# A change to a kernel

A Trainium2 kernel in Tile. Each change is traced through the code before it is run; then its result is given, and at the end why.

## The inputs

From the reference program:

~~~python
D_MODEL = 1024
BATCH = 1
SEQ = 1024
DEPTH = 1
DEC_BATCH = 8
DEC_SEQ = 8
PAST_LEN = 8192
PAGE_SIZE = 128
N_MEM = 256
D_A = 384
D_B = 384
N_XHEADS = 4
XHEAD_DIM = 64
D_X = N_XHEADS * XHEAD_DIM
D_MIX = D_A + D_B + D_X
CONV_A = 3
CONV_B = 31
SPLIT_SIZES = (D_A, D_A, D_A, D_A, D_B, D_B, D_B, D_X, D_X)
D_IN = 4 * D_A + 3 * D_B + 2 * D_X
EPS = 1e-6
kernel_name = "hybrid_shortconv_conformer_memxattn_step"
_first_inputs = setup_inputs
_narrow_inputs = setup_inputs
~~~

The reference program's inputs, by name, type and shape:

~~~text
x_prompt: float32 [1, 1024, 1024]
x_sample: float32 [8, 8, 1024]
state_conv_a: float32 [1, 8, 2, 384]
state_conv_b: float32 [1, 8, 30, 384]
cache_mem_k: float32 [1, 8, 256, 4, 64]
cache_mem_v: float32 [1, 8, 256, 4, 64]
mem_prompt: float32 [1, 256, 1024]
g_norm: float32 [1, 1024]
w_in: float32 [1, 1024, 3200]
w_conv_a: float32 [1, 3, 384]
b_conv_a: float32 [1, 384]
w_conv_b: float32 [1, 31, 384]
b_conv_b: float32 [1, 384]
ln_g: float32 [1, 384]
ln_b: float32 [1, 384]
w_out: float32 [1, 1024, 1024]
g_mem: float32 [1, 1024]
w_mem_k: float32 [1, 1024, 256]
w_mem_v: float32 [1, 1024, 256]
g_final: float32 [1024]
~~~

## The kernel

This version passes the check below.

~~~python
from collections import deque
from contextlib import ExitStack
import concourse.bass as bass
import concourse.tile as tile
from concourse import mybir
from concourse._compat import with_exitstack
from concourse.masks import make_identity
F32 = mybir.dt.float32
F32R = mybir.dt.float32r
AF = mybir.ActivationFunctionType
ALU = mybir.AluOpType
AX = mybir.AxisListType
D = 1024
KT = 8
SEQ = 1024
NB = 8
NS = 64
NT = SEQ + NS
NMEM = 256
EPS = 1e-6
SCALE = 0.125
NBIG = 45
A0, A1, A2, A3, A4, A5 = 2, 9, 5, 3, 3, 1
S0, S1, S2, S3 = 4, 7, 6, 2
L0, L1, L2 = 1, 3, 2
T1, T2, T3 = 2, 2, 3
TAPPRI = 100
WARM = 8
HEAD = [(0, 256), (256, 384), (640, 448)]
REST = [(0, 384), (384, 384), (768, 320)]
NHEAD = 4
RAW = 640
@with_exitstack
def hybrid_trunk_kernel(
    ctx: ExitStack,
    tc: tile.TileContext,
    x_prompt, x_sample, state_conv_a, state_conv_b, cache_mem_k, cache_mem_v, mem_prompt,
    g_norm, w_in, w_conv_a, b_conv_a, w_conv_b, b_conv_b, ln_g, ln_b, w_out, g_mem,
    w_mem_k, w_mem_v, g_final,
    y_prompt, y_sample, nca_p, ncb_p, nmk, nmv, nca_s, ncb_s,
):
    nc = tc.nc
    S, G, T = nc.scalar, nc.gpsimd, nc.tensor
    last_v = [None]
    class Vector:
        def __getattr__(self, op):
            f = getattr(nc.vector, op)
            def call(*a, **k):
                r = f(*a, **k)
                last_v[0] = r.ins
                return r
            return call
    V = Vector()
    cst = ctx.enter_context(tc.tile_pool(name="cst", bufs=1))
    sml = ctx.enter_context(tc.tile_pool(name="sml", bufs=3))
    big = ctx.enter_context(tc.tile_pool(name="big", bufs=NBIG))
    mmp = ctx.enter_context(tc.tile_pool(name="mmp", bufs=4, space=bass.MemoryType.PSUM))
    sdp = ctx.enter_context(tc.tile_pool(name="sdp", bufs=4, space=bass.MemoryType.PSUM))
    uid = [0]
    def nm(s):
        uid[0] += 1
        return f"{s}_{uid[0]}"
    def B(s, dt=F32, cols=NT):
        return big.tile([128, cols], dt, tag="b", name=nm(s))
    def SD():
        return sdp.tile([128, 512], F32, tag="s", name=nm("sd"))
    def MM():
        return mmp.tile([128, 512], F32, tag="m", name=nm("mm"))
    def SM(s, cols):
        return sml.tile([128, cols], F32, tag=f"{s}{cols}", name=nm(s))
    pe_t, dve_t = [0.0], [0.0]
    steps, taps = deque(), deque()
    def mm(out, lhsT, rhs, start, stop, cost):
        T.matmul(out, lhsT, rhs, start=start, stop=stop)
        pe_t[0] += cost
    def mm3(out, lhs, rhs, n, first, last):
        mm(out, lhs[0], rhs[0], first, last, max(n / 2.4, 107))
    def tr(out, in_, n):
        T.transpose(out, in_, ident[:n, :n])
        pe_t[0] += 107
    def dv(ns):
        dve_t[0] += ns
    def run_taps(n):
        if not taps:
            return
        anchor = last_v[0]
        with tc.issue_after(anchor), tc.high_priority(offset=-TAPPRI):
            for _ in range(min(n, len(taps))):
                taps.popleft()()
    def taps_per(n):
        return 3 if n < NHEAD else T1 if n < 11 else T2 if n < 13 else T3
    def side():
        if steps:
            f = steps.popleft()
            if f is not None:
                f()
    def mk(f, *a):
        return lambda: f(*a)
    def flush_steps():
        while steps:
            side()
    epst = cst.tile([128, 1], F32, name="epst")
    warm = cst.tile([128, 1], F32, name="warm")
    ident = cst.tile([128, 128], F32, name="ident")
    identr = cst.tile([128, 128], F32R, name="identr")
    graw = cst.tile([8, 128], F32, name="graw")
    gT = cst.tile([128, 16], F32, name="gT")
    prm = [cst.tile([128, 54], F32, name=f"prm{j}") for j in range(3)]
    u_s = [cst.tile([128, 334], F32, name=f"us{j}") for j in range(3)]
    s_s = [cst.tile([128, 82], F32, name=f"ss{j}") for j in range(3)]
    qblk = cst.tile([128, 2, NB, 32], F32, name="qblk")
    gf = [None]
    def rstd_chain(ss, n, mean_n, rows=128):
        y = SM("y", n)
        S.activation(y[:rows], ss, AF.Sqrt, bias=epst[:rows], scale=1.0 / mean_n)
        v = SM("v", n)
        V.tensor_scalar(v[:rows], ss, 1.0 / mean_n, EPS, ALU.mult, ALU.add)
        y0 = SM("y0", n)
        V.reciprocal(y0[:rows], y[:rows])
        t = SM("t", n)
        V.tensor_tensor(t[:rows], y0[:rows], v[:rows], ALU.mult)
        t2 = SM("t2", n)
        V.tensor_tensor(t2[:rows], t[:rows], y0[:rows], ALU.mult)
        t3 = SM("t3", n)
        V.tensor_scalar(t3[:rows], t2[:rows], -0.5, 1.5, ALU.mult, ALU.add)
        dv(800)
        return y0, t3
    hh = [None] * KT
    hl = [None] * KT
    xt = [None] * 9
    xrows = [128] * 8 + [64]
    xcols = [i * 128 for i in range(9)]
    groups = [[0, 1], [2, 3, 4], [5, 6, 7, 8]]
    def x_src(i):
        return x_prompt[0, i * 128:(i + 1) * 128, :] if i < 8 else x_sample.rearrange("b t d -> (b t) d")
    def x_load(i):
        xt[i] = xt[i] or B("x", cols=D)
        if xrows[i] < 128:
            G.memset(xt[i][xrows[i]:], 0.0)
        nc.sync.dma_start(xt[i][:xrows[i]], x_src(i))
    class Norm:
        def __init__(self, ts, rows):
            self.ts, self.rows, self.n = ts, rows, len(ts)
            self.ss = SM("ss", self.n)
            if min(rows) < 128:
                G.memset(self.ss, 1.0)
        def square(self, i):
            r = self.rows[i]
            junk = B("junk", cols=D)
            S.activation(junk[:r], self.ts[i][:r], AF.Square, accum_out=self.ss[:r, i:i + 1])
        def square_v(self, i):
            junk = B("junk", cols=D)
            V.tensor_tensor_reduce(
                junk, self.ts[i], self.ts[i], 1.0, 0.0, ALU.mult, ALU.add, self.ss[:, i:i + 1]
            )
            dv(1130)
        def chain(self):
            self.y0, self.t3 = rstd_chain(self.ss, self.n, D)
        def factor(self):
            self.f = SM("f", self.n)
            V.tensor_tensor(self.f, self.y0, self.t3, ALU.mult)
        def scale_act(self, i):
            r, t = self.rows[i], self.ts[i]
            S.activation(t[:r], t[:r], AF.Copy, scale=self.f[:r, i:i + 1])
        def scale(self, i, eng=None):
            r, t = self.rows[i], self.ts[i]
            (eng or V).tensor_scalar(t[:r], t[:r], self.y0[:r, i:i + 1], self.t3[:r, i:i + 1], ALU.mult, ALU.mult)
            if eng is None:
                dv(660)
    def x_half(i, h, q):
        if h == 0:
            xt[i] = B("x", cols=D)
        q.dma_start(xt[i][:, h * 512:h * 512 + 512], x_src(i)[:, h * 512:h * 512 + 512])
    def rescale(k):
        a, b = hh[k][:, :RAW], hl[k][:, :RAW]
        t = B("t", cols=RAW)
        V.tensor_tensor(t, a.bitcast(F32), b.bitcast(F32), ALU.add)
        V.tensor_tensor(t, t, rrow[0], ALU.mult)
        S.copy(a, t)
        V.tensor_sub(b, t, a.bitcast(F32))
        dv(1900)
    def gm_T():
        ps = SD()
        T.transpose(ps[:, 0:8], graw, ident[:8, :8])
        V.tensor_copy(gT[:, 8:16], ps[:, 0:8])
    def x_T(c, k):
        x_ev(c, k, x_tr(c, k))
    def x_tr(c, k):
        off, n = HEAD[c]
        ps = SD()
        for i in groups[c]:
            o = xcols[i] - off
            tr(ps[:, o:o + 128], xt[i][:, k * 128:(k + 1) * 128], 128)
        return ps
    def x_ev(c, k, ps):
        x_ev_hi(c, k, ps)
        x_ev_lo(c, k, ps)
    def x_ev_hi(c, k, ps):
        off, n = HEAD[c]
        S.activation(hh[k][:, off:off + n], ps[:, :n], AF.Copy, scale=gT[:, k:k + 1])
    def x_ev_lo(c, k, ps):
        off, n = HEAD[c]
        V.scalar_tensor_tensor(
            hl[k][:, off:off + n], ps[:, :n], gT[:, k:k + 1],
            hh[k][:, off:off + n].bitcast(F32), ALU.mult, ALU.subtract,
        )
        dv(n / 0.96 + 130)
    order = (
        [("a", 0, 12), ("a", 1, 13), ("a", 2, 14), ("g", 0, 15)]
        + [("cg", 0, 3), ("v", 0, 6), ("bg", 0, 0), ("g", 1, 16), ("g", 2, 17)]
        + [("q", 0, 21), ("q", 1, 22)]
        + [(t, j, b + j) for j in (1, 2) for t, b in (("cg", 3), ("v", 6), ("bg", 0))]
        + [("zA", j, 9 + j) for j in range(3)]
        + [("zX", j, 23 + j) for j in range(2)]
        + [("zB", j, 18 + j) for j in range(3)]
    )
    NCT = len(order)
    raw, whi, wlo = {}, {}, {}
    hrw, hwh, hwl = [None] * 4, [None] * 4, [None] * 4
    def hsl(k):
        return slice((k % 2) * 512, (k % 2) * 512 + 512)
    def hw_load(k, q=nc.sync):
        if k % 2 == 0:
            hrw[k // 2] = B("wr", cols=D)
        c0 = order[0][2] * 128
        q.dma_start(hrw[k // 2][:, hsl(k)], w_in[0, k * 128:(k + 1) * 128, c0:c0 + 512])
    def hw_hi(k, copy):
        if k % 2 == 0:
            hwh[k // 2] = B("wh", F32R, D)
            hwl[k // 2] = B("wl", F32R, D)
        c0 = (k % 2) * 512
        for a in (range(c0, c0 + 512, 256) if k == 0 else ()):
            copy(hwh[0][:, a:a + 256], hrw[0][:, a:a + 256])
        if k:
            copy(hwh[k // 2][:, hsl(k)], hrw[k // 2][:, hsl(k)])
    def hw_lo(k):
        V.tensor_sub(hwl[k // 2][:, hsl(k)], hrw[k // 2][:, hsl(k)], hwh[k // 2][:, hsl(k)].bitcast(F32))
        dv(602)
    def w_block(n, k, lo):
        if n < NHEAD:
            o = (k % 2) * 512 + n * 128
            return (hwl if lo else hwh)[k // 2][:, o:o + 128]
        return (wlo if lo else whi)[n][:, k * 128:(k + 1) * 128]
    def w_load(n):
        if n >= NCT:
            return
        c0 = order[n][2] * 128
        raw[n] = B("wr", cols=D)
        nc.sync.dma_start(
            raw[n].rearrange("p (k c) -> p k c", k=KT),
            w_in[0, :, c0:c0 + 128].rearrange("(k p) c -> p k c", p=128),
        )
    def split(dst_hi, dst_lo, src, a, b):
        S.copy(dst_hi[:, a:b], src[:, a:b])
        V.tensor_sub(dst_lo[:, a:b], src[:, a:b], dst_hi[:, a:b].bitcast(F32))
        dv((b - a) / 0.96 + 69)
    def w_hi(n, copy):
        whi[n] = B("wh", F32R, D)
        wlo[n] = B("wl", F32R, D)
        for a in (0, 512):
            copy(whi[n][:, a:a + 512], raw[n][:, a:a + 512])
    def w_lo(n):
        for a in (0, 512):
            V.tensor_sub(wlo[n][:, a:a + 512], raw[n][:, a:a + 512], whi[n][:, a:a + 512].bitcast(F32))
            dv(602)
    def w_split(n, half):
        if n >= NCT:
            return
        if half == 0:
            whi[n] = B("wh", F32R, D)
            wlo[n] = B("wl", F32R, D)
        split(whi[n], wlo[n], raw[n], half * 512, half * 512 + 512)
    u_p = [None] * 3
    accB = [None] * 3
    W31, WA, BB, BA, LG, LB = 16, 47, 50, 51, 52, 53
    def tb(ap):
        return ap.rearrange("p (b t) -> p t b", b=NB)
    def queue_taps(j):
        w = prm[j][:, W31:W31 + 31]
        def tap(k):
            if k == 0:
                accB[j] = B("accB")
            acc = accB[j][:, :SEQ]
            src = u_p[j][:, k:k + SEQ]
            if k == 0:
                V.tensor_scalar(acc, src, w[:, 0:1], prm[j][:, BB:BB + 1], ALU.mult, ALU.add)
            else:
                V.scalar_tensor_tensor(acc, src, w[:, k:k + 1], acc, ALU.mult, ALU.add)
            dv(1200)
        reds = []
        def products(k0, nk):
            pr = B("prod", cols=D)
            p3 = pr[:, :nk * NS].rearrange("p (k i) -> p k i", i=NS)
            for k in range(nk):
                src = u_s[j][:, (k0 + k) * NB:(k0 + k) * NB + NS]
                S.activation(p3[:, k, :], src, AF.Copy, scale=w[:, k0 + k:k0 + k + 1])
            r = sml.tile([128, NS], F32, tag="red", name=nm("red"), bufs=2)
            V.reduce_sum(r, pr[:, :nk * NS].rearrange("p (k i) -> p i k", i=NS), axis=AX.X)
            dv(1000)
            reds.append(r)
        def total():
            V.scalar_tensor_tensor(
                tb(accB[j][:, SEQ:]), reds[0].rearrange("p (t b) -> p t b", b=NB), prm[j][:, BB:BB + 1],
                reds[1].rearrange("p (t b) -> p t b", b=NB), ALU.add, ALU.add,
            )
            dv(200)
        for k in range(31):
            taps.append(mk(tap, k))
            if k == 10:
                taps.append(mk(products, 0, 16))
            if k == 20:
                taps.append(mk(products, 16, 15))
        taps.append(total)
    sig = [None] * 3
    s_p = [None] * 3
    cgt = [None]
    tA = [None] * 3
    Q = [None] * 4
    aO = [None] * 2
    mh, ml = [None] * KT, [None] * KT
    ms = [None]
    def chunks(n):
        return HEAD if n < NHEAD else REST
    def pieces(ch):
        off, n = ch
        np_ = min(off + n, SEQ) - off
        return off, n, np_, n - np_
    rawc, rrow = [False], [None]
    def take(dst, ps, off, n):
        if rawc[0]:
            V.tensor_tensor(dst, ps[:, :n], rrow[0][:, off:off + n], ALU.mult)
            dv(n / 0.96 + 70)
        else:
            S.copy(dst, ps[:, :n])
    def us_new(j):
        return u_s[j][:, 240:304].rearrange("p (t b) -> p t b", b=NB)
    def ev_a(c, ps, j):
        off, n, p, s = pieces(c)
        if c[0] == 0:
            u_p[j] = B("u")
            G.memset(u_p[j][:, 0:30], 0.0)
        take(u_p[j][:, 30 + off:30 + off + p], ps, off, p)
        if s:
            S.copy(us_new(j), tb(ps[:, p:n]))
    def ev_g(c, ps, j):
        off, n, p, s = pieces(c)
        if c[0] == 0:
            sig[j] = B("sig")
        if j == 0:
            take(sig[j][:, off:off + n], ps, off, n)
            if s:
                S.activation(sig[0], sig[0], AF.Sigmoid)
                V.tensor_tensor(u_p[0][:, 30:30 + SEQ], u_p[0][:, 30:30 + SEQ], sig[0][:, :SEQ], ALU.mult)
                dv(1140)
        else:
            S.activation(sig[j][:, off:off + n], ps[:, :n], AF.Sigmoid)
            u = u_p[j][:, 30 + off:30 + off + p]
            V.tensor_tensor(u, u, sig[j][:, off:off + p], ALU.mult)
            dv(p / 0.96 + 70)
        if s:
            V.tensor_tensor(us_new(j), us_new(j), tb(sig[j][:, SEQ:NT]), ALU.mult)
            V.tensor_copy(u_s[j][:, 304:334], u_p[j][:, SEQ:SEQ + 30])
            dv(250)
            queue_taps(j)
    def ev_q(c, ps, j):
        off, n, p, s = pieces(c)
        if c[0] == 0:
            for i in range(2):
                Q[2 * j + i] = B("Q", F32R, SEQ)
        qs = [(Q[2 * j + i], slice(64 * i, 64 * i + 64), slice(64 - 64 * i, 128 - 64 * i)) for i in range(2)]
        for i, (q, a, b) in enumerate(qs):
            S.copy(q[a, off:off + p], ps[a, :p])
            if s:
                h = 2 * j + i
                S.copy(qblk[a, j, :, h * 8:h * 8 + 8], ps[a, p:n].rearrange("p (b t) -> p b t", b=NB))
        for q, a, b in qs:
            V.tensor_sub(q[b, off:off + p], ps[a, :p], q[a, off:off + p].bitcast(F32))
            dv(p / 0.96 + 70)
    def ev_cg(c, ps, j):
        off, n, _, _ = pieces(c)
        if cgt[0] is None or (c[0] == 0 and j):
            cgt[0] = B("cg")
        take(cgt[0][:, off:off + n], ps, off, n)
    def ev_v(c, ps, j):
        off, n, p, s = pieces(c)
        if c[0] == 0:
            s_p[j] = B("s")
            G.memset(s_p[j][:, 0:2], 0.0)
        V.tensor_tensor(s_p[j][:, 2 + off:2 + off + p], ps[:, :p], cgt[0][:, off:off + p], ALU.mult)
        dv(p / 0.96 + 70)
        if s:
            V.tensor_tensor(
                s_s[j][:, 16:80].rearrange("p (t b) -> p t b", b=NB),
                tb(ps[:, p:n]), tb(cgt[0][:, SEQ:NT]), ALU.mult,
            )
            V.tensor_copy(s_s[j][:, 80:82], s_p[j][:, SEQ:SEQ + 2])
            conv_a(j)
    def conv_a(j):
        if True:
            tA[j] = B("tA")
            ws = [prm[j][:, WA + k:WA + k + 1] for k in range(3)]
            b = prm[j][:, BA:BA + 1]
            o, os_ = tA[j][:, :SEQ], tb(tA[j][:, SEQ:])
            def ssl(k):
                return s_s[j][:, k * NB:k * NB + NS].rearrange("p (t b) -> p t b", b=NB)
            V.tensor_scalar(o, s_p[j][:, 0:SEQ], ws[0], b, ALU.mult, ALU.add)
            V.tensor_scalar(os_, ssl(0), ws[0], b, ALU.mult, ALU.add)
            for k in (1, 2):
                V.scalar_tensor_tensor(o, s_p[j][:, k:k + SEQ], ws[k], o, ALU.mult, ALU.add)
                V.scalar_tensor_tensor(os_, ssl(k), ws[k], os_, ALU.mult, ALU.add)
            dv(4000)
    def ev_bg(c, ps, j):
        off, n, _, _ = pieces(c)
        V.tensor_tensor(tA[j][:, off:off + n], ps[:, :n], tA[j][:, off:off + n], ALU.mult)
        dv(n / 0.96 + 70)
    sz = [None]
    def ev_z(c, ps, kk, src):
        off, n, p, s = pieces(c)
        if c[0] == 0:
            sz[0] = B("sz")
            mh[kk] = B("mh", F32R, SEQ)
            ml[kk] = B("ml", F32R, SEQ)
        m = src[:, off:off + n]
        S.activation(sz[0][:, off:off + n], ps[:, :n], AF.Silu)
        V.tensor_tensor(m, sz[0][:, off:off + n], m, ALU.mult)
        S.copy(mh[kk][:, off:off + p], m[:, :p])
        V.tensor_sub(ml[kk][:, off:off + p], m[:, :p], mh[kk][:, off:off + p].bitcast(F32))
        dv(2 * n / 0.96 + 140)
        if s:
            hi = ms[0][:, kk * 128:kk * 128 + 64]
            lo = ms[0][:, kk * 128 + 64:kk * 128 + 128]
            S.copy(hi, m[:, p:n])
            V.tensor_sub(lo, m[:, p:n], hi.bitcast(F32))
            dv(140)
    def evac(n, c, ps):
        kind, j, _ = order[n]
        c = chunks(n)[c]
        rawc[0] = n < NHEAD and c[0] < RAW
        if kind == "zA":
            ev_z(c, ps, j, tA[j])
        elif kind == "zB":
            ev_z(c, ps, 3 + j, accB[j])
        elif kind == "zX":
            ev_z(c, ps, 6 + j, aO[j])
        else:
            {"g": ev_g, "a": ev_a, "q": ev_q, "cg": ev_cg, "v": ev_v, "bg": ev_bg}[kind](c, ps, j)
    def pass_k(n, c, ps, p, k, last=2):
        off, N = chunks(n)[c]
        h = hl if p == 2 else hh
        mm(
            ps[:, :N], w_block(n, k, p == 1), h[k][:, off:off + N],
            p == 0 and k == 0, p == last and k == KT - 1, N / 2.4,
        )
    def pass_(n, c, ps, p):
        for k in range(KT):
            pass_k(n, c, ps, p, k)
            if k in (3, 7):
                side()
    def proj(n, c):
        ps = MM()
        for p in range(3):
            pass_(n, c, ps, p)
        evac(n, c, ps)
        run_taps(taps_per(n))
    stb = [None] * 2
    prw = [None]
    def load_params():
        q = nc.sync
        prow = prw[0] = B("prow", cols=384)
        G.memset(prow, 0.0)
        q.dma_start(prow[0:16, :], state_conv_a[0].rearrange("b p c -> (b p) c"))
        q.dma_start(prow[W31:W31 + 31, :], w_conv_b[0])
        q.dma_start(prow[WA:WA + 3, :], w_conv_a[0])
        q.dma_start(prow[BB:BB + 1, :], b_conv_b)
        q.dma_start(prow[BA:BA + 1, :], b_conv_a)
        q.dma_start(prow[LG:LG + 1, :], ln_g)
        q.dma_start(prow[LB:LB + 1, :], ln_b)
        for h in range(2):
            stb[h] = B("stb", cols=384)
            G.memset(stb[h][96:128], 0.0)
            q.dma_start(stb[h][:120], state_conv_b[0, 4 * h:4 * h + 4].rearrange("b p c -> (b p) c"))
        G.memset(qblk, 0.0)
    def params_T(j):
        ps = SD()
        cs = slice(j * 128, j * 128 + 128)
        tr(ps[:, 0:128], prw[0][:, cs], 128)
        tr(ps[:, 128:256], stb[0][:, cs], 128)
        tr(ps[:, 256:384], stb[1][:, cs], 128)
        V.tensor_copy(prm[j], ps[:, 0:54])
        V.tensor_copy(
            s_s[j][:, 0:16].rearrange("p (t b) -> p b t", b=NB),
            ps[:, 0:16].rearrange("p (b t) -> p b t", b=NB),
        )
        for h in range(2):
            V.tensor_copy(
                u_s[j][:, 0:240].rearrange("p (t b) -> p b t", b=NB)[:, 4 * h:4 * h + 4],
                ps[:, 128 + 128 * h:248 + 128 * h].rearrange("p (b t) -> p b t", b=4),
            )
        dv(700)
    mt = [None] * 2
    mT = {}
    wm = {}
    kv = [None]
    kvv = [None]
    KH, KL = [None], [None]
    def mem_load():
        for i in range(2):
            mt[i] = B("mem", cols=D)
            nc.sync.dma_start(mt[i], mem_prompt[0, i * 128:(i + 1) * 128, :])
    def mem_norm():
        n = Norm(mt, [128, 128])
        for i in range(2):
            n.square(i)
        n.chain()
        for i in range(2):
            n.scale(i)
    def mem_T(k2):
        if k2 == 0:
            for s in ("h0", "h1", "l0", "l1"):
                mT[s] = B("mT", F32R, D)
        ps = SD()
        for a in range(2):
            k = 2 * k2 + a
            for i in range(2):
                tr(ps[:, a * 256 + i * 128:a * 256 + i * 128 + 128], mt[i][:, k * 128:(k + 1) * 128], 128)
        for a in range(2):
            k = 2 * k2 + a
            hi = mT[f"h{k // 4}"][:, (k % 4) * 256:(k % 4) * 256 + 256]
            lo = mT[f"l{k // 4}"][:, (k % 4) * 256:(k % 4) * 256 + 256]
            p = ps[:, a * 256:a * 256 + 256]
            S.activation(hi, p, AF.Copy, scale=gT[:, 8 + k:9 + k])
            V.scalar_tensor_tensor(lo, p, gT[:, 8 + k:9 + k], hi.bitcast(F32), ALU.mult, ALU.subtract)
            dv(400)
    def wm_load(q):
        wm["r", q] = B("wmr", cols=D)
        r = wm["r", q].rearrange("p (a c) -> p a c", a=2)
        nc.sync.dma_start(r[:, :, 0:256], w_mem_k[0, q * 256:q * 256 + 256, :].rearrange("(a p) c -> p a c", p=128))
        nc.sync.dma_start(r[:, :, 256:512], w_mem_v[0, q * 256:q * 256 + 256, :].rearrange("(a p) c -> p a c", p=128))
    def wm_split(q, half):
        if half == 0:
            wm["h", q] = B("wmh", F32R, D)
            wm["l", q] = B("wml", F32R, D)
        split(wm["h", q], wm["l", q], wm["r", q], half * 512, half * 512 + 512)
    kvps = [None] * 2
    def kv_mm(q, i):
        if q == 0:
            kvps[i] = SD()
        for a in range(2):
            k = 2 * q + a
            for wk, hk in (("h", "h"), ("l", "h"), ("h", "l")):
                mm(
                    kvps[i], mT[f"{hk}{k // 4}"][:, (k % 4) * 256 + i * 128:(k % 4) * 256 + i * 128 + 128],
                    wm[wk, q][:, a * 512:a * 512 + 512],
                    k == 0 and wk == "h" and hk == "h", k == KT - 1 and hk == "l", 216,
                )
    def kv_ev(i):
        if i == 0:
            kv[0] = B("kv", cols=D)
            kvv[0] = B("kd", cols=D)
        S.copy(kv[0][:, i * 512:i * 512 + 512], kvps[i])
        for r in range(2):
            V.tensor_copy(
                kvv[0][:, i * 512:i * 512 + 512].rearrange("p (h r d) -> p h r d", h=4, r=2)[:, :, r, :],
                kvps[i][:, 0:256].rearrange("p (h d) -> p h d", h=4),
            )
        dv(700)
        nc.sync.dma_start(nmk[0, 0, i * 128:i * 128 + 128].rearrange("m h d -> m (h d)"), kv[0][:, i * 512:i * 512 + 256])
        nc.sync.dma_start(nmv[0, 0, i * 128:i * 128 + 128].rearrange("m h d -> m (h d)"), kv[0][:, i * 512 + 256:i * 512 + 512])
    def k_T(hp):
        if hp == 0:
            KH[0] = B("KH", F32R, D)
            KL[0] = B("KL", F32R, D)
        ps = SD()
        for a in range(2):
            for i in range(2):
                h = 2 * hp + a
                tr(ps[:, a * 256 + i * 128:a * 256 + i * 128 + 128], kvv[0][:, i * 512 + h * 128:i * 512 + h * 128 + 128], 128)
        sl = slice(hp * 512, hp * 512 + 512)
        S.copy(KH[0][:, sl], ps)
        V.tensor_sub(KL[0][:, sl], ps, KH[0][:, sl].bitcast(F32))
        dv(600)
    P_, PT, mx_, sm_ = {}, {}, {}, {}
    def at_scores(i):
        if i == 0:
            for p in range(2):
                aO[p] = B("aO")
        tk = slice(i * 128, i * 128 + 128)
        P_[i] = B("P", cols=D)
        mx = SM("mx", 4)
        nb = SM("nb", 4)
        sm_[i] = SM("sm", 4)
        bank = []
        for hp in range(2):
            ps = SD()
            bank.append(ps)
            for a in range(2):
                h = 2 * hp + a
                for n, kk in enumerate((KH[0], KL[0])):
                    mm(ps[:, a * 256:a * 256 + 256], Q[h][:, tk], kk[:, h * 256:h * 256 + 256], n == 0, n == 1, 109)
            V.reduce_max(mx[:, 2 * hp:2 * hp + 2], ps.rearrange("p (a b) -> p a b", a=2), axis=AX.X)
        V.tensor_scalar(nb, mx, -SCALE, None, ALU.mult)
        dv(1300)
        for h in range(4):
            S.activation(
                P_[i][:, h * 256:h * 256 + 256], bank[h // 2][:, (h % 2) * 256:(h % 2) * 256 + 256],
                AF.Exp, bias=nb[:, h:h + 1], scale=SCALE, accum_out=sm_[i][:, h:h + 1],
            )
    def at_norm(i):
        rc = SM("rc", 4)
        V.reciprocal(rc, sm_[i])
        dv(100)
        for h in range(4):
            p = P_[i][:, h * 256:h * 256 + 256]
            S.activation(p, p, AF.Copy, scale=rc[:, h:h + 1])
    def at_T(i):
        PT[i] = B("PT", cols=D)
        for q in range(2):
            ps = SD()
            for a in range(4):
                c = (q * 4 + a) * 128
                tr(ps[:, a * 128:a * 128 + 128], P_[i][:, c:c + 128], 128)
            S.copy(PT[i][:, q * 512:q * 512 + 512], ps)
    def at_pv(i):
        banks = [SD(), SD()]
        for hp in range(2):
            for t in range(4):
                for m in range(2):
                    for a in range(2):
                        h = 2 * hp + a
                        mm(
                            banks[hp][a * 64:a * 64 + 64, t * 128:t * 128 + 128],
                            kv[0][:, m * 512 + 256 + h * 64:m * 512 + 256 + h * 64 + 64],
                            PT[i + t][:, (h * 2 + m) * 128:(h * 2 + m) * 128 + 128],
                            m == 0, m == 1, 57,
                        )
        for hp in range(2):
            S.copy(aO[hp][:, i * 128:i * 128 + 512], banks[hp])
    kc, vc, KTs, Os, Pts = {}, {}, {}, {}, {}
    def c_load(g, p):
        b0 = g * 4 + 2 * p
        for d, src in ((kc, cache_mem_k), (vc, cache_mem_v)):
            d[g, p] = B("cache", cols=D)
            for i in range(2):
                nc.sync.dma_start(
                    d[g, p][:, i * 512:i * 512 + 512].rearrange("p (m c) -> p m c", m=2),
                    src[0, b0 + i].rearrange("(m p) h d -> p m (h d)", p=128),
                )
    def sa_T(g, bp, p):
        if bp == 0:
            KTs[g, p] = B("KTs", cols=D)
        ps = SD()
        for i in range(2):
            for m in range(2):
                c = (i * 2 + m)
                tr(ps[:, c * 128:c * 128 + 128], kc[g, bp][:, c * 256 + p * 128:c * 256 + p * 128 + 128], 128)
        o = KTs[g, p][:, bp * 512:bp * 512 + 512]
        S.copy(o, ps)
    def sa_scores():
        banks = [SD(), SD()]
        for g in range(2):
            for p in range(2):
                for b in range(4):
                    mm(
                        banks[g][b * 32:b * 32 + 32, 0:256], qblk[:, p, g * 4 + b, :],
                        KTs[g, p][:, b * 256:b * 256 + 256], p == 0, p == 1, 55,
                    )
        for g in range(2):
            ps = banks[g]
            mx, nb = SM("mx", 1), SM("nb", 1)
            P_["s", g] = B("Ps", cols=256)
            sm_["s", g] = SM("sm", 1)
            V.reduce_max(mx, ps[:, 0:256], axis=AX.X)
            V.tensor_scalar(nb, mx, -SCALE, None, ALU.mult)
            S.activation(P_["s", g], ps[:, 0:256], AF.Exp, bias=nb, scale=SCALE, accum_out=sm_["s", g])
            dv(500)
    def sa_norm(g):
        rc = SM("rc", 1)
        V.reciprocal(rc, sm_["s", g])
        V.tensor_scalar(P_["s", g], P_["s", g], rc, None, ALU.mult)
        dv(400)
    def sa_pT(g):
        ps = SD()
        for m in range(2):
            tr(ps[:, m * 128:m * 128 + 128], P_["s", g][:, m * 128:m * 128 + 128], 128)
        Pts[g] = B("Pts", cols=256)
        V.tensor_copy(Pts[g], ps[:, 0:256])
        dv(330)
    def sa_pv():
        banks = [SD(), SD()]
        for g in range(2):
            for m in range(2):
                for b in range(4):
                    mm(
                        banks[g][b * 32:b * 32 + 32, 0:256],
                        Pts[g][:, m * 128 + b * 32:m * 128 + b * 32 + 32],
                        vc[g, b // 2][:, (b % 2) * 512 + m * 256:(b % 2) * 512 + m * 256 + 256],
                        m == 0, m == 1, 55,
                    )
        for g in range(2):
            Os[g] = B("Os", cols=256)
            S.copy(Os[g], banks[g][:, 0:256])
    def sa_out(g):
        ps = SD()
        for p in range(2):
            tr(ps[:, p * 128:p * 128 + 128], Os[g][:, p * 128:p * 128 + 128], 128)
        for p in range(2):
            for i in range(2):
                h = 2 * p + i
                r = slice(i * 64, i * 64 + 64)
                V.tensor_copy(
                    aO[p][r, SEQ + g * 32:SEQ + g * 32 + 32].rearrange("p (b t) -> p b t", b=4),
                    ps[r, p * 128:p * 128 + 128].rearrange("p (b h t) -> p b h t", b=4, h=4)[:, :, h, :],
                )
        dv(500)
    def st_out():
        tb_ = B("ncb", cols=384)
        ta = B("nca", cols=384)
        ps = SD()
        for j in range(3):
            T.transpose(ps[:, j * 128:j * 128 + 128], u_s[j][:, 206:334], ident)
        pe_t[0] += 321
        S.copy(tb_, ps[:, :384])
        ps = SD()
        for j in range(3):
            T.transpose(ps[:18, j * 128:j * 128 + 128], s_s[j][:, 64:82], ident)
        pe_t[0] += 321
        S.copy(ta[:18], ps[:18, :384])
        for t in range(8):
            nc.sync.dma_start(ncb_s[0, :, 22 + t, :], tb_[34 + t * 8:34 + t * 8 + 8])
        nc.sync.dma_start(ncb_s[0, :, 0:22, :], state_conv_b[0, :, 8:30, :])
        nc.sync.dma_start(ncb_p[0, 0], tb_[98:128])
        for t in range(2):
            nc.sync.dma_start(nca_s[0, :, t, :], ta[t * 8:t * 8 + 8])
        nc.sync.dma_start(nca_p[0, 0], ta[16:18])
    lnx = {}
    lst = {}
    lncols = [i * 128 for i in range(8)] + [NT - 128]
    def ln_in(i):
        if i == 0:
            for s in ("sum", "sq"):
                lst[s] = SM(f"ln{s}", 9)
                G.memset(lst[s], 0.0)
        if i % 2 == 0:
            lnx[i // 2] = B("lnx", cols=768)
        ps = SD()
        for j in range(3):
            T.transpose(ps[:, j * 128:j * 128 + 128], accB[j][:, lncols[i]:lncols[i] + 128], ident)
        pe_t[0] += 321
        S.activation(
            lnx[i // 2][:, (i % 2) * 384:(i % 2) * 384 + 384], ps[:, :384], AF.Copy,
            accum_out=lst["sum"][:, i:i + 1],
        )
    def ln_mean():
        lst["nmu"] = SM("lnnmu", 9)
        V.tensor_scalar(lst["nmu"], lst["sum"], -1.0 / 384, None, ALU.mult)
        dv(100)
    def ln_sq(i):
        t = lnx[i // 2][:, (i % 2) * 384:(i % 2) * 384 + 384]
        junk = SD()
        S.activation(junk[:, :384], t, AF.Square, bias=lst["nmu"][:, i:i + 1], accum_out=lst["sq"][:, i:i + 1])
    def ln_rstd():
        y0, t3 = rstd_chain(lst["sq"], 9, 384)
        lst["r"] = SM("lnr", 9)
        V.tensor_tensor(lst["r"], y0, t3, ALU.mult)
    def ln_scale(i):
        t = lnx[i // 2][:, (i % 2) * 384:(i % 2) * 384 + 384]
        V.tensor_scalar(t, t, lst["nmu"][:, i:i + 1], lst["r"][:, i:i + 1], ALU.add, ALU.mult)
        dv(330)
    def ln_out(j, g):
        ps = SD()
        for n, i in enumerate(((0, 1, 2, 3), (4, 5, 6, 7), (8,))[g]):
            o = (i % 2) * 384 + j * 128
            tr(ps[:, n * 128:n * 128 + 128], lnx[i // 2][:, o:o + 128], 128)
        src = ps if g < 2 else ps[:, 64:128]
        n = 512 if g < 2 else NS
        S.activation(
            accB[j][:, g * 512:g * 512 + n], src, AF.Silu,
            bias=prm[j][:, LB:LB + 1], scale=prm[j][:, LG:LG + 1],
        )
    worder = [0, 1, 2, 6, 7, 3, 4, 5]
    wo_r, wo_h, wo_l = {}, {}, {}
    def wo_load(k):
        wo_r[k] = B("wor", cols=D)
        nc.sync.dma_start(wo_r[k], w_out[0, k * 128:(k + 1) * 128, :])
    def wo_split(k, half):
        if half == 0:
            wo_h[k] = B("woh", F32R, D)
            wo_l[k] = B("wol", F32R, D)
        split(wo_h[k], wo_l[k], wo_r[k], half * 512, half * 512 + 512)
    def out_tile(i, hook=None):
        sample = i == 8
        rows = 64 if sample else 128
        xr = xres[i]
        banks = [MM(), MM()]
        for n, k in enumerate(worder):
            if hook:
                hook(n)
            for f in range(2):
                cs = slice(f * 512, f * 512 + 512)
                if sample:
                    st = ms[0][:, k * 128:k * 128 + 128]
                    mm(banks[f], st, wo_h[k][:, cs], n == 0, False, 216)
                    mm(banks[f], st, wo_l[k][:, cs], False, n == KT - 1, 216)
                else:
                    out_mm(banks[f], i, n, k, cs, n == KT - 1)
        ss = SM("oss", 2)
        for f in range(2):
            cs = slice(f * 512, f * 512 + 512)
            if sample:
                t = B("half", cols=512)
                S.copy(t[:64], banks[f][64:128])
                V.tensor_tensor(xr[:64, cs], xr[:64, cs], t[:64], ALU.add)
            V.tensor_tensor(xr[:rows, cs], banks[f][:rows], xr[:rows, cs], ALU.add)
            junk = SD()
            S.activation(junk[:rows], xr[:rows, cs], AF.Square, accum_out=ss[:rows, f:f + 1])
        s1 = SM("os1", 1)
        V.tensor_tensor(s1[:rows], ss[:rows, 0:1], ss[:rows, 1:2], ALU.add)
        y0, t3 = rstd_chain(s1[:rows], 1, D, rows)
        dst = y_sample.rearrange("b t d -> (b t) d") if sample else y_prompt[0, i * 128:i * 128 + 128, :]
        r = SM("r", 1)
        V.tensor_tensor(r[:rows], y0[:rows], t3[:rows], ALU.mult)
        V.scalar_tensor_tensor(xr[:rows], xr[:rows], r[:rows], gf[0][:rows, :D], ALU.mult, ALU.mult)
        nc.sync.dma_start(dst, xr[:rows])
    def out_mm(bank, i, n, k, cs, last):
        w = cs.stop - cs.start
        a, b = mh[k][:, i * 128:i * 128 + 128], ml[k][:, i * 128:i * 128 + 128]
        mm(bank[:, :w], a, wo_h[k][:, cs], n == 0, False, w / 2.4)
        mm(bank[:, :w], b, wo_h[k][:, cs], False, False, w / 2.4)
        mm(bank[:, :w], a, wo_l[k][:, cs], False, last, w / 2.4)
    def out_last(i):
        xr = xres[i]
        yg = B("yg", cols=D)
        ss = SM("oss", 3)
        pre = SM("opre", 1)
        parts = [slice(0, 512), slice(512, 768), slice(768, 1024)]
        rh, rl = B("rh", F32R, 256), B("rl", F32R, 256)
        S.copy(identr, ident)
        split(rh, rl, xr[:, parts[2]], 0, 256)
        for f, cs in enumerate(parts):
            w = cs.stop - cs.start
            bank = MM()
            if f == 2:
                mm(bank[:, :w], identr, rh, True, False, w / 2.4)
                mm(bank[:, :w], identr, rl, False, False, w / 2.4)
            for n, k in enumerate(worder):
                out_mm(bank, i, n + (f == 2), k, cs, n == KT - 1)
            res = bank[:, :w] if f == 2 else xr[:, cs]
            if f < 2:
                V.tensor_tensor(res, bank[:, :w], res, ALU.add)
            junk = SD()
            S.activation(junk[:, :w], res, AF.Square, accum_out=ss[:, f:f + 1])
            if f == 1:
                V.tensor_tensor(pre, ss[:, 0:1], ss[:, 1:2], ALU.add)
                V.tensor_scalar(pre, pre, 1.0 / D, EPS, ALU.mult, ALU.add)
            V.scalar_tensor_tensor(yg[:, cs], res, -0.5, gf[0][:, cs], ALU.mult, ALU.mult)
        y, v, y0, t, r = (SM(n, 1) for n in ("y", "v", "y0", "t", "t3"))
        S.activation(y, ss[:, 2:3], AF.Sqrt, bias=pre, scale=1.0 / D)
        V.scalar_tensor_tensor(v, ss[:, 2:3], 1.0 / D, pre, ALU.mult, ALU.add)
        V.reciprocal(y0, y)
        V.scalar_tensor_tensor(t, y0, v, y0, ALU.mult, ALU.mult)
        V.scalar_tensor_tensor(r, t, -3.0, y0, ALU.add, ALU.mult)
        dst = y_prompt[0, i * 128:i * 128 + 128]
        for cs in (slice(0, 320), slice(320, 640)):
            V.tensor_scalar(yg[:, cs], yg[:, cs], r, None, ALU.mult)
            nc.sync.dma_start(dst[:, cs], yg[:, cs])
        cs = slice(640, 1024)
        S.activation(yg[:, cs], yg[:, cs], AF.Copy, scale=r)
        nc.scalar.dma_start(dst[:, cs], yg[:, cs])
    xres = {}
    def xres_load(i):
        xres[i] = B("xres", cols=D)
        nc.sync.dma_start(xres[i][:xrows[i]], x_src(i))
    def startup():
        V.memset(epst, EPS)
        make_identity(nc, ident)
        x_half(0, 0, nc.sync)
        nc.scalar.dma_start(graw, g_norm[0].rearrange("(k p) -> k p", p=128))
        x_half(1, 0, nc.sync)
        hw_load(0, nc.scalar)
        hw_load(1, nc.scalar)
        S.activation(warm, epst, AF.Sqrt)
        hw_load(2)
        for i in (0, 1):
            x_half(i, 1, nc.sync)
        for k in (3, 4, 5):
            hw_load(k)
        x_load(2)
        for k in (6, 7):
            hw_load(k)
        for i in range(3, 8):
            x_load(i)
        for k in range(KT):
            hh[k] = B("hh", F32R)
            hl[k] = B("hl", F32R)
        wps = MM()
        for _ in range(WARM):
            T.matmul(wps[:, :128], ident, ident, start=True, stop=True)
        xt[8] = B("x", cols=D)
        n0, n1, n2 = (Norm([xt[i] for i in g], [xrows[i] for i in g]) for g in groups)
        rrow[0] = B("rrow", cols=RAW)
        fb = B("fb", cols=RAW)
        def r_bc(norm, off):
            norm.chain()
            norm.factor()
            for i in range(norm.n):
                o = off + i * 128
                V.tensor_scalar(fb[:, o:o + 128], ident, 0.0, norm.f[:, i:i + 1], ALU.mult, ALU.add)
            dv(500)
        def r_tr(c):
            ps = SD()
            off, n = HEAD[c]
            for o in range(0, n, 128):
                tr(ps[:, o:o + 128], fb[:, off + o:off + o + 128], 128)
            return ps
        banks = [SD() for _ in range(4)]
        def x0_tr(k, i):
            tr(banks[k][:, i * 128:i * 128 + 128], xt[i][:, k * 128:(k + 1) * 128], 128)
        T.transpose(wps[:, 256:264], graw, ident[:8, :8])
        V.tensor_copy(gT[:, 0:8], wps[:, 256:264])
        for k in range(3):
            for i in (0, 1):
                x0_tr(k, i)
        acc = [MM() for _ in range(NHEAD)]
        def p(k, j):
            for n in range(NHEAD):
                pass_k(n, 0, acc[n], j, k, 1)
        def hi(k):
            x_ev_hi(0, k, banks[k])
        def lo(k):
            x_ev_lo(0, k, banks[k])
        def late(k):
            banks.append(SD())
            for i in (0, 1):
                x0_tr(k, i)
        hw_hi(0, V.tensor_copy)
        hi(0)
        hi(1)
        lo(0)
        hw_lo(0)
        p(0, 0)
        for i in (0, 1):
            x0_tr(3, i)
        hw_hi(1, S.copy)
        lo(1)
        hw_lo(1)
        p(0, 2)
        p(0, 1)
        hi(2)
        hi(3)
        lo(2)
        p(1, 0)
        hw_hi(2, S.copy)
        hw_lo(2)
        lo(3)
        p(1, 2)
        p(1, 1)
        x_load(8)
        mem_load()
        load_params()
        nc.sync.dma_start(graw, g_mem[0].rearrange("(k p) -> k p", p=128))
        w_load(NHEAD)
        late(4)
        late(5)
        p(2, 0)
        hw_hi(3, S.copy)
        hi(4)
        hi(5)
        hw_lo(3)
        lo(4)
        lo(5)
        p(2, 2)
        p(2, 1)
        late(6)
        late(7)
        p(3, 0)
        hw_hi(4, S.copy)
        hi(6)
        hi(7)
        hw_lo(4)
        lo(6)
        lo(7)
        p(3, 2)
        p(3, 1)
        n0.square(0)
        hw_hi(5, S.copy)
        hw_lo(5)
        p(4, 0)
        n0.square(1)
        p(4, 2)
        p(4, 1)
        hw_hi(6, S.copy)
        hw_lo(6)
        p(5, 0)
        hw_hi(7, S.copy)
        r_bc(n0, 0)
        hw_lo(7)
        p(5, 2)
        p(5, 1)
        t1 = [x_tr(1, 0), x_tr(1, 1)]
        p(6, 0)
        x_ev(1, 0, t1[0])
        x_ev(1, 1, t1[1])
        p(6, 2)
        p(6, 1)
        rps = r_tr(0)
        S.copy(rrow[0][:, :256], rps[:, :256])
        t1.append(x_tr(1, 2))
        x_ev_hi(1, 2, t1[2])
        for n in range(NHEAD):
            for j in (0, 2, 1):
                pass_k(n, 0, acc[n], j, KT - 1, 1)
            if n == 0:
                t1.append(x_tr(1, 3))
                x_ev_hi(1, 3, t1[3])
                n1.square(0)
            evac(n, 0, acc[n])
        x_ev_lo(1, 2, t1[2])
        x_ev_lo(1, 3, t1[3])
        acc = [MM() for _ in range(NHEAD)]
        for k in range(KT):
            if k > 3:
                x_ev(1, k, t1[k])
            for n in range(NHEAD):
                pass_k(n, 1, acc[n], 0, k)
            if k + 4 < KT:
                t1.append(x_tr(1, k + 4))
            if k in (4, 5):
                n1.square(k - 3)
        r_bc(n1, 256)
        for i in range(4):
            n2.square(i)
        n2.chain()
        n2.factor()
        n2.scale_act(0)
        n2.scale(1)
        n2.scale_act(2)
        n2.scale(3)
        for n in range(NHEAD):
            pass_(n, 1, acc[n], 1)
        rps = r_tr(1)
        V.tensor_copy(rrow[0][:, 256:RAW], rps[:, :RAW - 256])
        steps.extend([None, None])
        for k in range(KT):
            steps.append(mk(x_T, 2, k))
        for n in range(NHEAD):
            pass_(n, 1, acc[n], 2)
            evac(n, 1, acc[n])
        flush_steps()
    if True:
        with tc.manual_schedule():
            startup()
        steps.append(mk(params_T, 0))
        for k in range(KT):
            steps += [mk(rescale, k)] + [None] * (k % 2)
        w_load(NHEAD + 1)
        for h in range(2):
            steps.append(mk(w_split, NHEAD, h))
        steps.append(mem_norm)
        for j in (1, 2):
            steps += [mk(params_T, j), None]
        steps.append(gm_T)
        for n in (0, 3, 1, 2):
            proj(n, 2)
        flush_steps()
        for n in range(NHEAD, NCT):
            w_load(n + 2)
            kind, j, _ = order[n]
            if n == NHEAD:
                for q in range(2):
                    wm_load(q)
                for k in range(4):
                    steps += [mk(mem_T, k), None, None]
                for q in range(4):
                    for h in range(2):
                        steps += [mk(wm_split, q, h), None]
                    steps += [None] * 4
                    for i in range(2):
                        steps += [mk(kv_mm, q, i), None, None]
                    if q < 2:
                        steps.append(mk(wm_load, q + 2))
                steps += [mk(kv_ev, 0), mk(kv_ev, 1)] + [None] * 6 + [mk(k_T, 0), mk(k_T, 1)]
            if n == 10:
                flush_steps()
            if n == 11:
                c_load(0, 0)
                NO = [None]
                steps += NO * A0
                steps += [mk(at_scores, 0)] + NO * A1 + [mk(at_norm, 0)] + NO * A2
                for i in range(8):
                    nxt = i < 7
                    steps += ([mk(at_scores, i + 1)] if nxt else []) + NO * A3
                    steps += [mk(at_T, i)] + NO * A4
                    steps += ([mk(at_norm, i + 1)] if nxt else []) + ([mk(at_pv, i - 3)] if i % 4 == 3 else []) + NO * A5
            if n == 12:
                c_load(0, 1)
            if n == 13:
                c_load(1, 0)
            if n == 14:
                c_load(1, 1)
                for g in range(2):
                    for bp in range(2):
                        for p in range(2):
                            steps.append(mk(sa_T, g, bp, p))
                            steps.append(None)
                steps.append(sa_scores)
                steps += [None] * S0
                for g in range(2):
                    steps.append(mk(sa_norm, g))
                steps += [None] * S1
                for g in range(2):
                    steps.append(mk(sa_pT, g))
                steps += [None] * S2
                steps.append(sa_pv)
                steps += [None] * S3
                for g in range(2):
                    steps.append(mk(sa_out, g))
            if n == 17:
                ms[0] = B("ms", F32R, D)
                steps.append(st_out)
            if n == 19:
                run_taps(1000)
                for i in range(9):
                    steps += [mk(ln_in, i), None]
                steps += [ln_mean, None]
                for i in range(9):
                    steps += [mk(ln_sq, i)]
                steps += [None] * L0 + [ln_rstd] + [None] * L1
                for g in range(3):
                    for i in ((0, 1, 2, 3), (4, 5, 6, 7), (8,))[g]:
                        steps.append(mk(ln_scale, i))
                    for j in range(3):
                        steps += [None] * L2 + [mk(ln_out, j, g)]
            if n == 22:
                flush_steps()
                gf[0] = B("gf", cols=D)
                nc.sync.dma_start(gf[0], g_final.partition_broadcast(128))
                wo_load(worder[0])
                wo_load(worder[1])
                xres_load(0)
            if n == 23:
                for k in (0, 1):
                    steps += [None, mk(wo_split, worder[k], 0), None, mk(wo_split, worder[k], 1)]
                wo_load(worder[2])
            for i, c in enumerate((2, 0, 1) if n == NHEAD else (0, 1, 2)):
                proj(n, c)
                if i < 2:
                    w_split(n + 1, i)
        flush_steps()
        def hook(n):
            for m in ((2, 3) if n == 0 else (n + 3,)):
                if m < KT:
                    if worder[m] not in wo_r:
                        wo_load(worder[m])
                    wo_split(worder[m], 0)
                    wo_split(worder[m], 1)
        for m in range(3, 6):
            wo_load(worder[m])
        xres_load(1)
        seq = [0, 8, 1, 2, 3, 4, 5, 6, 7]
        xres_load(8)
        for n, i in enumerate(seq):
            if n + 2 < 9 and seq[n + 2] not in xres:
                xres_load(seq[n + 2])
            if n == 8:
                out_last(i)
            else:
                out_tile(i, hook if n == 0 else None)
_INS = [
    "x_prompt", "x_sample", "state_conv_a", "state_conv_b", "cache_mem_k", "cache_mem_v", "mem_prompt",
    "g_norm", "w_in", "w_conv_a", "b_conv_a", "w_conv_b", "b_conv_b", "ln_g", "ln_b", "w_out", "g_mem",
    "w_mem_k", "w_mem_v", "g_final",
]
_OUTS = [
    ((1, 1024, 1024), "float32"), ((8, 8, 1024), "float32"), ((1, 1, 2, 384), "float32"),
    ((1, 1, 30, 384), "float32"), ((1, 1, 256, 4, 64), "float32"), ((1, 1, 256, 4, 64), "float32"),
    ((1, 8, 2, 384), "float32"), ((1, 8, 30, 384), "float32"),
]
def kernel(**inputs):
    import numpy as _np
    import concourse.bacc as _bacc
    import concourse.tile as _tile
    from concourse import mybir as _mybir
    from concourse.bass_utils import run_bass_kernel_spmd as _run
    nc = _bacc.Bacc("TRN2", target_bir_lowering=False, num_devices=1)
    arrays, args = {}, []
    for name in _INS:
        a = _np.ascontiguousarray(inputs[name])
        arrays[f"in_{name}_dram"] = a
        args.append(nc.dram_tensor(f"in_{name}_dram", a.shape, _mybir.dt.from_np(a.dtype), kind="ExternalInput").ap())
    for i, (shape, dtype) in enumerate(_OUTS):
        dt = _mybir.dt.from_np(_np.dtype(dtype))
        args.append(nc.dram_tensor(f"out_{i}_dram", shape, dt, kind="ExternalOutput").ap())
    with _tile.TileContext(nc) as tc:
        hybrid_trunk_kernel(tc, *args)
    r = _run(nc, [arrays], core_ids=[0])
    return tuple(r.results[0][f"out_{i}_dram"] for i in range(len(_OUTS)))
~~~

## The check

Each version is built for the chip and then run in the instruction-level simulator with its race detector on. The run must end, and the outputs must be finite and agree with the reference within bounds. A version can fail by a data race, a semaphore race, a deadlock, NaN or inf, wrong values, a read of memory that it has not written, or a refusal by the build. The simulator fills memory that was never written with NaN and refuses most reads of bytes that still belong to an earlier tile. Tile gives a tile its slot at its first write; tiles of one tag take their slots in the order in which the code first writes them, while other ready work may be reordered; a deadlock over slots is found when the kernel is built.

## Change 1, to the kernel above

~~~diff
--- before.py
+++ after.py
@@ -620,21 +620,21 @@
                 c = (q * 4 + a) * 128
                 tr(ps[:, a * 128:a * 128 + 128], P_[i][:, c:c + 128], 128)
             S.copy(PT[i][:, q * 512:q * 512 + 512], ps)
-    def at_pv(i):
-        banks = [SD(), SD()]
+    def at_pv():
         for hp in range(2):
-            for t in range(4):
+            banks = [SD(), SD()]
+            for i in range(8):
                 for m in range(2):
                     for a in range(2):
                         h = 2 * hp + a
                         mm(
-                            banks[hp][a * 64:a * 64 + 64, t * 128:t * 128 + 128],
+                            banks[i // 4][a * 64:a * 64 + 64, (i % 4) * 128:(i % 4) * 128 + 128],
                             kv[0][:, m * 512 + 256 + h * 64:m * 512 + 256 + h * 64 + 64],
-                            PT[i + t][:, (h * 2 + m) * 128:(h * 2 + m) * 128 + 128],
+                            PT[i][:, (h * 2 + m) * 128:(h * 2 + m) * 128 + 128],
                             m == 0, m == 1, 57,
                         )
-        for hp in range(2):
-            S.copy(aO[hp][:, i * 128:i * 128 + 512], banks[hp])
+            for j in range(2):
+                S.copy(aO[hp][:, j * 512:j * 512 + 512], banks[j])
     kc, vc, KTs, Os, Pts = {}, {}, {}, {}, {}
     def c_load(g, p):
         b0 = g * 4 + 2 * p
@@ -1090,7 +1090,7 @@
                     nxt = i < 7
                     steps += ([mk(at_scores, i + 1)] if nxt else []) + NO * A3
                     steps += [mk(at_T, i)] + NO * A4
-                    steps += ([mk(at_norm, i + 1)] if nxt else []) + ([mk(at_pv, i - 3)] if i % 4 == 3 else []) + NO * A5
+                    steps += ([mk(at_norm, i + 1)] if nxt else []) + ([at_pv] if i == 7 else []) + NO * A5
             if n == 12:
                 c_load(0, 1)
             if n == 13:
~~~

### Trace

1. Diff, in order.
 - `at_pv` loses its argument. It takes two fresh `SD()` banks per `hp` (tag "s", 4 slots) instead of two per call.
 - Loop `for i in range(8)`: output `banks[i // 4]`, columns `(i % 4) * 128`, stationary operand from `kv[0]`, moving operand `PT[i]`, for all eight `PT`.
 - Copies: `aO[hp][:, j * 512:j * 512 + 512]` from `banks[j]`.
 - Schedule: `[at_pv]` is queued only at `i == 7`. Formerly it was queued at i=3 and i=7.
 - Tags touched: "b" (NBIG = 45 slots) through longer `PT` lifetimes and a later first write of `aO`, and "s".

2. Indices and operands. For hp=0, i=5, m=1, a=1: h=1, output rows 64..127 of `banks[1]` at columns 128..255, and `PT[5]` columns (2+1)*128 = 384..511. `at_T` put those there from `P_[5]` columns 384..511, which are head 1, memory half 1. The copy with j=1 goes to `aO[0]` columns 512..1023, tokens 512..1023. Trip i=0 and trip i=7 fit the same way. Values and shapes close.

3. PSUM groups. Does a `start` clear another group's open sum? The m=0 pair (a=0, a=1) opens two groups in one bank, in rows 0..63 and 64..127, which are different quadrants. By the Trainium skill's PSUM page the zero region is bank × quadrants written, so they do not touch. Each next i starts after the previous i's m=1 has finished its sum. Cleared bits leave data in place. Closed.

4. "s" slots. Two banks for hp=0 and two for hp=1 make four; the hp=0 banks are freed by S copies. The only outside need of those copies is a "b" slot for `aO[0]`, which leads to the slot count.

5. When do steps run? `pass_` calls `side()` twice, so a `proj` takes 6 steps and one n takes 18. After the flush at n=10, n=11 consumes indices 0..17, n=14 takes 54..71, n=15 takes 72..89. The prefix is A0 + 1 + A1 + 1 + A2 = 18. Each i then takes 10: scores(i+1) at 18+10i, `at_T(i)` four later, `at_norm(i+1)` eight later. So scores(6) is index 68, in n=14's third chunk; `at_T(5)` is index 72, in n=15's first; `at_pv` is index 95, in n=16.

6. Which "b" tiles exist when `P_[6]` is first written (the Exp in scores(6))?
 - `hh`, `hl`: 16, read up to n=24.
 - `accB`: 3. Taps per j are 34; with 9 run before n=4, 2 per proj up to n=12 and 3 after, 63 are done at the end of n=12, so `accB[2]` (tap 69) is written in n=13.
 - `u_p[2]`: 1. Its last tap falls in n=17, tied by `issue_after` behind a vector instruction there.
 - `tA[0]`, `tA[1]`: 2, waiting for zA.
 - `Q`: 4; `KH`, `KL`: 2; scores(7) still reads them.
 - `kv`: 1.
 - Cache: 8. `c_load` at n=11, 12, 13, 14 writes two tiles each; `sa_T` and `sa_pv` come later.
 - `PT[0]`..`PT[4]`: 5, because the first reader is now the single `at_pv`.
 - `P_[5]`: 1, until `at_T(5)`.
 - `whi[15]`, `wlo[15]`: 2, written by `w_split` after proj(14,0).
 - `raw[16]`: 1, loaded at the start of n=14.
 - `cgt[0]` of j=2: 1, read by `ev_v` in n=15.
 Total 47. `aO` is not counted: its tile() call is in scores(0), but its slot comes at its first write, now in the late `at_pv`.

7. Can ready work run ahead and free some of the 47? Test each.
 - `whi[15]`, `wlo[15]`: the matmuls of proj(15, 0..2) need three of the four "m" banks and no "b" tile, so they can run early. Two freed: 45.
 - `cgt[0]`: its last reads are in `ev_v`, whose output `s_p[2]` is a "b" tile first written after `P_[6]`. Held.
 - `raw[16]`: splits into `whi[16]`, later in order. Held.
 - `P_[5]`: its last readers are its transposes, which need two "s" banks. Likely held.
 - `Q`, `KH`, `KL`: scores(7) needs two "s" banks. The four are held by scores(6), whose Exp waits for `P_[6]`, and by `at_T(5)`, whose copies wait for `PT[5]`. Held.
 - `PT[0..4]`, `kv`: `at_pv` needs `PT[7]`. Held.
 - `u_p[2]`: n=15's third-chunk taps are anchored behind `conv_a(2)`, which writes `tA[2]`, a later tile. Held.
 - The cache needs `KTs`, later; `accB`, `tA`, `hh`, `hl` wait on n=17 and beyond. Held.
 That leaves 45 tiles in 45 slots, likely none releasable before `P_[6]` is written.

8. Does this count fit the passing kernel? There, at the same point, `at_pv(0)` has freed `PT[0..3]` and written both `aO`: 47 − 4 + 2 = 45, minus the two freed weight tiles is 43, and `P_[6]` makes 44. Next `prod` makes 45, and once its `reduce_sum` has released it `raw[17]` makes 45 again; after scores(6) finishes, two "s" banks free and scores(7)'s matmuls can run, while `PT[5]` can have the slot of `P_[5]`, which `at_T(5)`'s own transposes release. The count agrees with NBIG = 45 passing with almost nothing spare. The change adds a net two at this point.

9. Remaining places. At `aO[0]` in n=16: 16 + 3 + 1 + 3 + 1 + 8 + 8 + 2 raw + 2 weights = 44, plus one, would just fit, since `Q`, `KH`, `KL` and all `P_` are gone. `sa_out` still writes `aO` after `at_pv`. No SBUF growth. Nothing else is at fault.

10. Forecast. The deciding fact is that the five `PT` tiles and the six `Q`/`KH`/`KL` tiles are held together while `P_[6]` asks for a 46th slot. The wait is likely circular: `P_[6]` waits for a release, and each release likely waits on `P_[6]` or a tile behind it. It should be met as a slot deadlock during the build, before any value matters. The margin is a single tile, so a small miscount would turn it into a pass.

Verdict before the run: it deadlocks (chance of passing: 17 in 100).

### Result

The version deadlocked.

~~~text
DeadlockException: Deadlock detected!
Tile wh_323_2339 (needed by I-2341, InstTensorCopy from kernel.py::254) is waiting for a slot of tag 'b' of pool 'big' (bufs=45); all of that tag's slots are held by KH_210_1463, KL_211_1464, PT_263_1959, PT_278_2055, PT_296_2165, PT_308_2253, P_316_2309, Q_217_1563, Q_218_1564, Q_225_1668, Q_226_1669, accB_130_754, accB_206_1452, accB_300_2207, cache_234_1766, cache_235_1769, cache_254_1911, cache_255_1914, cache_283_2094, cache_284_2097, cache_312_2276, cache_313_2279, cg_322_2334, hh_13_125, hh_15_127, hh_17_129, hh_19_131, hh_21_133, hh_23_135, hh_25_137, hh_27_139, hl_14_126, hl_16_128, h [cut]
Tile sd_342_2469 (needed by I-2470, InstMatmult from kernel.py::79) is waiting for a slot of tag 's' of pool 'sdp' (bufs=4); all of that tag's slots are held by sd_327_2357, sd_328_2363, sd_335_2410, sd_336_2416.
If the tiles on a line above must be live at the same time, raise bufs= for their tag or give some of them another tag.
  line 1193, in kernel: with _tile.TileContext(nc) as tc:
~~~

## Trying a fix

Steps 6 and 10 found the fault, one tile late: the refused slot is that of wh_323, `whi[15]`, before `P_[6]`. The cut list shows PT_263, PT_278, PT_296, PT_308 beside eight cache tiles, unread until n=16. The repair must free slots; loading the caches later keeps the single `at_pv`.

~~~diff
--- before.py
+++ after.py
@@ -1083,5 +1083,4 @@
                 flush_steps()
             if n == 11:
-                c_load(0, 0)
                 NO = [None]
                 steps += NO * A0
@@ -1092,10 +1091,9 @@
                     steps += [mk(at_T, i)] + NO * A4
                     steps += ([mk(at_norm, i + 1)] if nxt else []) + ([at_pv] if i == 7 else []) + NO * A5
-            if n == 12:
+            if n == 16:
+                c_load(0, 0)
                 c_load(0, 1)
-            if n == 13:
                 c_load(1, 0)
             if n == 14:
-                c_load(1, 1)
                 for g in range(2):
                     for bp in range(2):
@@ -1116,4 +1114,5 @@
                     steps.append(mk(sa_out, g))
             if n == 17:
+                c_load(1, 1)
                 ms[0] = B("ms", F32R, D)
                 steps.append(st_out)
~~~

Without cache tiles, program order holds at most 44 tiles of tag "b" in n=14 and n=15. In n=16 six cache tiles bring `at_pv` to at most 44, both `aO` included. The first `sa_T` is step index 97, in n=16; the first that reads `kc[1, 1]` is 109, in n=17, so each load precedes its reader. The "s" line should vanish with the "b" wait. The risk is a miscounted late tile from n=16 on; SBUF does not grow. Chance of passing: 90 in 100.

The patched version passed the check.

The patch cures the fault for the check, and the single `at_pv` stays; it was not run on a chip. The pass shows that the later loads free enough slots, not that each count of 44 is exact or each moved load needed. "one tile late" is false: after `whi[15]`, `wlo[15]` and `PT[4]` are first written before `P_[6]`. Given up is the early prefetch of the cache tiles; no other place needs mending.

## Why change 1 failed

The check's rule decides: a slot is given at the first write, and tiles of one tag are first written in code order, so a later tile cannot pass the blocked one. In the earlier passing kernel the call of `at_pv` queued at i=3 protected these lines: it is first in line to release four `PT` tiles and writes two `aO`, which left about 43 slots held here.

On a chip. The build stops while the instructions are being ordered, so no program exists and nothing reaches a chip.

The trace in hindsight. The forecast was right, and its root, long-lived `PT` tiles beside eight cache tiles in 45 slots, holds; the tile it blamed is wrong. Step 6 decided it.

Step 7, "Two freed: 45": `whi[15]` never got a slot; it is the blocked tile. Step 7 also gives `at_T(5)` the two "s" banks that `at_T(4)` holds, as `PT[4]` has no slot yet; `at_T(5)` still waits for its first. Step 10, "the five `PT` tiles" and "`P_[6]` asks for a 46th slot": four `PT` tiles are held, and `whi[15]` asks first. Step 6's own list gives it: 47 − `PT[4]` − 2 weights + `raw[15]` = 45. Step 10's "The margin is a single tile" is false too: with one slot more, `whi[15]` would take it and `wlo[15]` would be refused, since `raw[15]` is not released before the split has written both.

The failing run never reached step 9's place at `aO[0]`. The patched version passed it, but with two fewer cache tiles there, so that count of 44 was not tested.

To carry over. When a change delays the only reader of pooled tiles, recount the tag's live tiles at each first write in code order from the old release point on, including weight splits and tiles prefetched early, and check which waiting copies in PSUM depend on later slots of that tag.
